# A change to a kernel

A Trainium2 kernel in raw Bass. Each change is traced through the code before it is run; then its result is given, and at the end why.

## The inputs

From the reference program:

~~~python
D_MODEL = 2048
BATCH = 1
SEQ = 512
DEPTH = 1
D_M = D_MODEL
N_M_HEADS = 8
M_V_DIM = D_M // N_M_HEADS
M_QK_DIM = M_V_DIM // 2
D_QK = N_M_HEADS * M_QK_DIM
D_G = D_MODEL
N_G_HEADS = 8
G_DIM = D_G // N_G_HEADS
D_MIX = D_M + D_G
CHUNK = 128
CONV_W = 4
EPS = 1e-6
COL_SIZES = (D_QK, D_QK, D_M, D_M, D_M, N_M_HEADS, N_M_HEADS, D_G, D_G, D_G)
D_IN = sum(COL_SIZES)
_first_inputs = first_inputs
_narrow_inputs = first_inputs
DEPTH_2 = 2
N_META = 16
D_MIX_2 = D_MODEL
CONV_W_2 = D_MIX_2 // 4
CONV_K = 31
HEAD_DIM = 64
N_HEADS = (D_MIX_2 // 2) // HEAD_DIM
N_KV = 4
GROUP = N_HEADS // N_KV
ATT_W = N_HEADS * HEAD_DIM
KV_W = N_KV * HEAD_DIM
WINDOW = 128
BLOCK = 128
ROT_DIM = HEAD_DIM // 4
ROPE_THETA = 500000.0
LRU_W = D_MIX_2 // 4
LRU_HEADS = 8
LRU_HEAD_DIM = LRU_W // LRU_HEADS
LRU_CONV_K = 4
LRU_C = 8.0
IN_WIDTHS = (CONV_W_2, CONV_W_2, CONV_W_2,
             ATT_W, KV_W, KV_W, ATT_W,
             LRU_W, LRU_W)
IN_TOTAL = sum(IN_WIDTHS)
LN_EPS = 1e-5
def setup_inputs(seed=0):
    out = dict(first_inputs(seed))
    for name, value in second_inputs(seed + 1).items():
        if name != "x":
            out[name + "_2"] = value
    return out
def setup_inputs(seed=0):
    import zlib
    import numpy as np
    out = dict(_drawn_inputs(seed))
    spreads = {}
    factors = {'ln_in_g_2': 2.855,
     'conv_dw_b_2': 8.0,
     'conv_ln_g_2': 52.567,
     'conv_ln_b_2': 53.044,
     'conv_pw_b_2': 38.531,
     'attn_sinks_2': 47.819,
     'lru_conv_b_2': 7.919,
     'lru_ba_2': 196.26,
     'lru_bx_2': 64.0,
     'ln_in_b_2': 3.76}
    for name, (base, spread) in spreads.items():
        noise = np.random.default_rng([zlib.crc32(name.encode()), seed]).standard_normal(out[name].shape)
        drawn = base * np.exp(spread * noise) if base else spread * noise
        out[name] = __import__('jax').numpy.asarray(drawn.astype(out[name].dtype))
    for name, factor in factors.items():
        out[name] = (out[name] * factor).astype(out[name].dtype)
    return out
~~~

## The kernel

This version passes the check below. Parts that the changes do not touch are left out, as marked.

~~~python
from contextlib import ExitStack
import numpy as np
import concourse.bass as bass
from concourse import mybir
F32 = mybir.dt.float32
F32R = mybir.dt.float32r
ACT = mybir.ActivationFunctionType
ALU = mybir.AluOpType
AX = mybir.AxisListType
ds = bass.ds
P = 128
D = 2048
KT = D // P
# ... lines 14 to 26 left out
L = NM + S
LH = L // 2
LAYERS = 2
CW = D // 4
CT = CW // P
# ... lines 32 to 34 left out
GROUP = 4
NH = NKV * GROUP
BLK = 128
LN_EPS = 1e-5
ALPHA = (2.0 * LAYERS) ** 0.25
RTAPS = 4
# ... lines 41 to 52 left out
U_LAYER = U_OUT_G + 8
N_LAYER = 29
O_K, O_V, O_GRP, O_CG, O_PW, O_OUT = 0, 1, 2, 18, 20, 21
Y_ATT, Y_LRU, Y_CONV = 0, 8, 12
K_IDENT, K_ONES, K_TRI, K_ROT = 0, P, 2 * P, 3 * P
K_MASK0 = 4 * P
K_MASK = K_MASK0 + NM + BLK
K_CAUS = K_MASK + NM + 2 * BLK
K_COS = K_CAUS + NM
K_SIN = K_COS + L
K_ALL = K_SIN + L
PR_NORM, PR_CONVW, PR_CONVB, PR_MNORM, PR_FINAL = 0, 16, 80, 96, 112
# ... lines 65 to 72 stand in the diff
def program(nc, a, out):
    consts = a["shape_constants"]
    x_t = nc.dram_tensor("x_feature_major", (P, KT, S), F32, kind="Internal").ap()
    x_res = nc.dram_tensor("residual_stream", (P, KT, L), F32, kind="Internal").ap()
    gate_rows = nc.dram_tensor("gate_rows", (H, 2, S), F32, kind="Internal").ap()
    w_in = a["w_in"].rearrange("(k p) n -> p k n", p=P)
    w_out = a["w_out"].rearrange("(k p) n -> p k n", p=P)
    w_in2 = a["w_in_2"].rearrange("l (k p) n -> p (l k) n", p=P)
    w_out2 = a["w_out_2"].rearrange("l (k p) n -> p (l k) n", p=P)
    w_pw = a["conv_pw_w_2"].rearrange("l (k p) n -> p (l k) n", p=P)
    x_nat = a["x"].rearrange("o (i p) d -> p (o i) d", p=P)
    out_nat = out.rearrange("o (i p) d -> p (o i) d", p=P)
    with ExitStack() as ctx:
        base = (nc.sbuf_base + 31) // 32 * 32
        limit = nc.sbuf_top
        class Region:
            def __init__(self, at):
                self.at = at
            def take(self, name, shape, dt=F32):
# ... lines 92 to 94 left out
                t = nc.alloc_sbuf_tensor_at(name, shape, dt, offset=self.at)
                self.at += (size + 31) // 32 * 32
                assert self.at <= limit, (name, self.at - limit)
                return t
        r0 = Region(base)
        ps = ctx.enter_context(nc.psum_tensor("ps", [P, 8, 512], F32))
        xh = r0.take("x_high", [P, KT, L], F32R)
        xl = r0.take("x_low", [P, KT, L], F32R)
        wh = r0.take("w_high", [P, 4, 4, 256], F32R)
        wl = r0.take("w_low", [P, 4, 4, 256], F32R)
        raw = r0.take("w_raw", [P, 4, 4, 256])
        ident = r0.take("ident", [P, P])
        ones = r0.take("ones", [P, P])
# ... lines 108 to 114 stand in the diff
        r1 = Region(big)
        yg = r1.take("y_g", [P, KT, S])
        ym_at = r1.at
        ym = r1.take("y_m", [P, KT, S])
        acc = nc.alloc_sbuf_tensor_at("acc", [P, KT, S], F32, offset=ym_at)
        work = r1.at
        xs = nc.alloc_sbuf_tensor_at("x_scaled", [P, ST, D], F32, offset=big)
        xn = nc.alloc_sbuf_tensor_at("x_natural", [P, ST, D], F32, offset=ym_at)
        rp = Region(work)
        stage = rp.take("x_stage", [P, 4, S])
        prow = rp.take("par_rows", [P, 2, P])
        ra = Region(ym_at)
# ... lines 127 to 137 left out
        assert ra.at <= work
# ... lines 139 to 152 left out
        pj_at = rc.at
        pj = rc.take("p_tiles", [P, 5 * 256])
        sq = nc.alloc_sbuf_tensor_at("square", [P, 2, S], F32, offset=pj_at)
        rd = nc.alloc_sbuf_tensor_at("recip_bc", [P, S], F32, offset=rc.at)
# ... lines 157 to 162 left out
        res = r2.take("residual", [P, KT, L])
        y2_at = r2.at
        y2 = r2.take("y_layer", [P, KT, L])
        work2 = r2.at
        rr = Region(big)
        krw = nc.alloc_sbuf_tensor_at("k_raw", [P, 2, L], F32, offset=big)
# ... lines 169 to 174 left out
        shape_at = rr.at
# ... lines 176 to 183 left out
        assert rr.at <= y2_at, rr.at - y2_at
        chi = nc.alloc_sbuf_tensor_at("c_high", [P, CT, L], F32R, offset=big)
        clo = nc.alloc_sbuf_tensor_at("c_low", [P, CT, L], F32R, offset=big + CT * L * 4)
        cgt = nc.alloc_sbuf_tensor_at("c_gate_silu", [P, CT, L], F32, offset=big + 2 * CT * L * 4)
        prow2 = nc.alloc_sbuf_tensor_at("par_rows_layer", [P, 2, P], F32, offset=work2)
# ... lines 189 to 195 left out
        rx = rw.take("rx_raw", [P, RTAPS + L])
        cacc = rw.take("c_partial", [P, L])
        wa = nc.alloc_sbuf_tensor_at("w_a_diag", [P, P], F32, offset=tri_at)
        wx = rw.take("w_x_diag", [P, P])
        half = (4 * (NM + 2 * BLK) + NM) * 4
        assert 2 * L * 4 <= half
        rcv = nc.alloc_sbuf_tensor_at("r_conv", [P, L], F32, offset=work2)
        rga = nc.alloc_sbuf_tensor_at("r_gate_a", [P, L], F32, offset=work2 + L * 4)
        rgx = nc.alloc_sbuf_tensor_at("r_gate_x", [P, L], F32, offset=work2 + half)
        rth = nc.alloc_sbuf_tensor_at("r_tanh", [P, L], F32, offset=work2 + half + L * 4)
        rgs = t1
        rn = Region(ro.at)
        mnat = nc.alloc_sbuf_tensor_at("meta_natural", [NM, D], F32, offset=rn.at)
        lrb = rn.take("norm_scale_bc", [P, L])
# ... lines 210 to 215 left out
        ssum = rn.take("rms_square_sum", [P, L])
        csq = nc.alloc_sbuf_tensor_at("c_square", [P, CT, L], F32, offset=big + 3 * CT * L * 4)
        outn = nc.alloc_sbuf_tensor_at("out_natural", [P, 4, ST, D // 4], F32, offset=big)
# ... lines 219 to 226 left out
        xh_done = sem("xh_done")
# ... lines 228 to 244 left out
        acc_in, tmp_used, meta_in, meta_tr, meta_ok = (
            sem("acc_in"), sem("tmp_used"), sem("meta_in"), sem("meta_tr"), sem("meta_ok"))
        ln_local, ln_mean, mu_ok, ln_m2, ln_mm, ln_rt, ln_sub, ln_t, y_full = (
            sem("ln_local"), sem("ln_mean"), sem("mu_ok"), sem("ln_m2"), sem("ln_mm"), sem("ln_rt"), sem("ln_sub"),
            sem("ln_t"), sem("y_full"))
# ... lines 250 to 257 left out
        c_taken, rw_in, r_conved, r_mm, r_act, r_act2, r_w, r_sqrt, lru_done, pads_ok = (
            sem("c_taken"), sem("rw_in"), sem("r_conved"), sem("r_mm"), sem("r_act"), sem("r_act2"), sem("r_w"), sem("r_sqrt"),
            sem("lru_done"), sem("pads_ok"))
# ... lines 261 to 271 left out
        plr = lambda c, n: pl[:, c // P, c % P:c % P + n]
        plc = lambda c: pl[:, c // P, c % P:c % P + 1]
# ... lines 274 to 276 left out
        def _(sp):
# ... lines 278 to 303 left out
            with sp.Fori(0, LAYERS) as l:
# ... lines 305 to 320 left out
                load(U + O_PW, lambda j, r: w_pw[:, ds(CT * l + r.start, 2), j * P:(j + 1) * P], wide=P)
                with sp.Fori(0, 8) as d:
                    load(U + O_OUT + d, lambda j, r: w_out2[:, ds(KT * l + (4 * j + CT) % KT + r.start, r.stop - r.start),
# ... lines 324 to 330 left out
        def _(pool):
# ... lines 332 to 353 left out
            pool.wait_ge(gr_stored, 16)
            pool.wait_ge(yg_done, H)
            with pool.Fori(0, H) as h:
                pool.wait_ge(h_ready, h)
                pool.dma_start(bc[:], gate_rows[ds(h, 1)].squeeze(0).partition_broadcast(P)).then_inc(bc_in, 16)
            pool.wait_ge(x_ready, 2 * KT)
            for i in range(4):
                pool.wait_ge(x_stored[i], 16 * KT // 4)
            pool.dma_start(acc[:], x_t).then_inc(acc_in, 16)
            pool.dma_start(mnat[:], a["meta_tokens_2"]).then_inc(meta_in, 16)
            def norm(n):
# ... lines 365 to 373 stand in the diff
                        w = a[name].rearrange("l h i j -> i (l h) j")
                        for o in range(2):
                            pool.dma_start(m[o * HD:(o + 1) * HD, o * HD:(o + 1) * HD].unsqueeze(1),
                                           w[:, ds(8 * l + 2 * g + o, 1), :]).then_inc(rw_in, 16)
                    G = NKV * l + g
                    A = NH * l + GROUP * g
                    W3 = NM + 2 * BLK
                    ct = y2[:, ds(Y_CONV + g, 1), :].squeeze(1)
                    def normed(i):
                        pool.drain()
                        pool.wait_ge(att_sum, A + i + 1)
# ... lines 385 to 391 left out
                    def taps(a0, a1):
                        for j in range(a0, a1):
                            wj = pl[:, 0, ds(CT * j + g, 1)].broadcast_to([P, L])
# ... lines 395 to 400 left out
                                ins = pool.tensor_tensor(ct, ct, t1[:], ALU.add)
                        return ins
                    pool.drain()
                    pool.wait_ge(res_out, 16 * l + 16)
                    pool.wait_ge(evac, 2 * (U_LAYER + N_LAYER * l + O_GRP + 4 * g + 1) + 2)
                    pool.tensor_tensor(cra[:, TAPS - 1:], cra[:, TAPS - 1:], agt[:, 0, :], ALU.mult).then_inc(c_gated, 1)
                    normed(0)
                    taps(0, 3)
                    normed(1)
                    taps(3, 6)
                    normed(2)
# ... lines 412 to 418 stand in the diff
                wc = slice(m * P, (m + 1) * P)
                pe.matmul(dst, wh[:, j, kt, wc], xh[:, k, tok], start=first, stop=False)
                pe.matmul(dst, wh[:, j, kt, wc], xl[:, k, tok], start=False, stop=False)
                return pe.matmul(dst, wl[:, j, kt, wc], xh[:, k, tok], start=False, stop=last)
            def three_t(dst, k, tok, j, kt, first, last):
                pe.matmul(dst, xh[:, k, tok], wh[:, j, kt, :], start=first, stop=False)
                pe.matmul(dst, xl[:, k, tok], wh[:, j, kt, :], start=False, stop=False)
                return pe.matmul(dst, xh[:, k, tok], wl[:, j, kt, :], start=False, stop=last)
            def begin(U, m):
                if not (isinstance(U, int) and U == 0):
                    pe.wait_ge(evac, 2 * U + m - 1)
# ... lines 430 to 550 left out
                last = pe.transpose(ps[:, 5, d * NM:(d + 1) * NM], mnat[:, d * P:(d + 1) * P], ident[0:NM, 0:NM])
            last.then_inc(meta_tr, 1)
            with pe.Fori(0, 8) as d:
                unit(U_OUT_G + d, 2 * KT)
            def sum_features(src, n, bank):
                for d in range(n):
                    for q in range(2):
                        last = pe.matmul(ps[:, bank + q, 0:LH], ones[:], src(d)[:, q * LH:(q + 1) * LH],
                                         start=(d == 0), stop=(d == n - 1))
                return last
            def norm(n):
                pe.wait_ge(ln_local, n + 1)
# ... lines 563 to 571 stand in the diff
                pe.wait_ge(pl_in, 16 * 12 * (l + 1))
                pe.transpose(ps[:, 4, 0:P], prow2[:, 0, :], ident[:])
                pe.transpose(ps[:, 5, 0:ROWS_L2], prow2[0:ROWS_L2, 1, :], ident[0:ROWS_L2, 0:ROWS_L2]).then_inc(pl_tr, 1)
                unit_tokens(U + O_V, fill, 0, [
                    [(ps[:, i // 2, i % 2 * 256:(i % 2 + 1) * 256], NM + i * P) for i in range(ST)],
                    [(ps[:, 2, 0:256], 0)]])
                with pe.Fori(0, NKV) as g:
                    V = U + O_GRP + 4 * g
                    G = NKV * l + g
                    A = NH * l + GROUP * g
                    def rotate(t):
                        if t == 0:
# ... lines 584 to 655 left out
                    def recur(t):
# ... lines 657 to 662 left out
                        for q in range(2):
                            last = pe.matmul(ps[:, 4 + q, 0:LH], (wa, wx)[t][:], rcv[:, q * LH:(q + 1) * LH],
                                             start=True, stop=True)
                        last.then_inc(r_mm, 1)
                    def behind(first):
                        def hook(n):
                            n += first
# ... lines 670 to 685 left out
                def c_mean():
# ... lines 687 to 689 left out
                    sum_features(lambda d: y2[:, Y_CONV + d, :], CT, 4).then_inc(cn_mean, 1)
                def c_var():
                    pe.wait_ge(cn_sq, CT * (l + 1))
                    sum_features(lambda d: csq[:, d, :], CT, 6).then_inc(cn_mm, 1)
                unit(U + O_CG, fill, wide=True, hook=lambda n: c_mean() if n == 6 else None)
                unit(U + O_CG + 1, fill, wide=True, hook=lambda n: c_var() if n == 0 else None)
                pe.wait_ge(c_ready, CT * (l + 1))
                pe.wait_ge(cn_rt, l + 1)
                pe.wait_ge(evac, 2 * (U + O_PW))
                for t in range(CT):
                    pe.wait_ge(lo_ready, 4 * (U + O_PW) + t + 1)
                    for k in range(CT):
                        for q in range(2):
                            tok = slice(q * LH, (q + 1) * LH)
                            dst = ps[:, 2 * t + q, 0:LH]
                            first = pe.matmul(dst, wh[:, t, k, 0:P], chi[:, k, tok], start=(k == 0), stop=False)
                            if t == k == q == 0:
                                first.then_inc(pass0_done, 1)
                            pe.matmul(dst, wh[:, t, k, 0:P], clo[:, k, tok], start=False, stop=False)
                            last = pe.matmul(dst, wl[:, t, k, 0:P], chi[:, k, tok], start=False, stop=(k == CT - 1))
# ... lines 710 to 716 stand in the diff
                    pe.wait_ge(y_full, LAYERS * KT + d + 1)
                    if k == 0 and q >= 2:
                        pe.wait_ge(fin_act, 2 * q - 2)
                        pe.wait_ge(fin_dve, 2 * q - 2)
                    for i in range(ST):
                        last = pe.transpose(ps[:, 4 * (q % 2) + i, k * P:(k + 1) * P], y2[:, d, NM + i * P:NM + (i + 1) * P], ident[:])
                last.then_inc(fin_tr, 1)
        @block.scalar
        def _(act):
            def high(U, j):
                act.wait_ge(raw_full[j], 32 * U + 32)
                if not (isinstance(U, int) and U == 0):
                    act.wait_ge(piece_used, 4 * U - 3 + j)
                act.activation(wh[:, j], raw[:, j], ACT.Copy).then_inc(hi_ready, 1)
# ... lines 731 to 735 left out
            def take(U, m, dst, src, fn=ACT.Copy, **kw):
# ... lines 737 to 742 left out
            act.sem_inc(x_ss, 1)
            for j in range(4):
                high(0, j)
            act.wait_ge(par_tr, 1)
            act.activation(par[:, 0, :], ps[:, 0, 0:P], ACT.Copy)
            act.activation(par[:, 1, 0:ROWS1], ps[:, 1, 0:ROWS1], ACT.Copy).then_inc(par_ok, 1)
            act.wait_ge(x_var, 1)
            act.activation(small[:, 8:12], small[:, 4:8], ACT.Sqrt).then_inc(x_sd, 1)
            for d in range(KT):
# ... lines 752 to 754 left out
                act.activation(stage[:, d % 4, :], ps[:, 4 + d % 4, :], ACT.Copy).then_inc(tr_raw_free, 1)
            act.drain()
            for d in range(KT):
                act.wait_ge(tr_sc, d + 1)
                act.activation(xh[:, d, 0:S], ps[:, 4 + d % 4, :], ACT.Copy, scale=par[:, 0, PR_NORM + d:PR_NORM + d + 1])\
                   .then_inc(xh_done, 1)
            take(0, 0, li[:], ps[0:H, 0, :], ACT.Identity, bias=small[0:H, 60:61])
            for j in range(4):
                high(1, j)
            take(0, 1, xf[:], ps[0:H, 1, :], ACT.Identity, bias=small[0:H, 61:62])
# ... lines 765 to 769 left out
            act.activation(wst[:].rearrange("p h t -> p (h t)"), ps[:, 4:6, :].rearrange("p a n -> p (a n)"), ACT.Copy)\
               .then_inc(wst_ok, 1)
            act.wait_ge(rs_mm, 1)
            act.activation(rsb[:].rearrange("p h t -> p (h t)"), ps[:, 6:8, :].rearrange("p a n -> p (a n)"), ACT.Copy)\
# ... lines 774 to 776 left out
            with act.Fori(0, H) as h:
                U = U_SGU + 3 * h
                act.wait_ge(vn_ready, h)
                for m in range(2):
                    take(U, m, vg[:, 2 * m:2 * m + 2, :], ps[:, m, :].rearrange("p (a n) -> p a n", a=2), ACT.Gelu_apprx_tanh)
                    if m == 0:
                        for j in range(4):
                            high(U + 1, j)
                act.wait_ge(a_var, h + 1)
                act.activation(small[:, 52:56], small[:, 48:52], ACT.Sqrt).then_inc(a_sd, 1)
                act.wait_ge(ug_used, h)
                for m in range(2):
                    take(U + 1, m, ug[:, m, :], ps[:, m, :], ACT.Gelu_apprx_tanh)
                    if m == 0:
                        for j in range(4):
                            high(U + 2, j)
                act.wait_ge(yg_done, h)
                for m in range(2):
                    take(U + 2, m, zg[:, m, :], ps[:, m, :], ACT.Silu)
                    if m == 0:
                        for j in range(4):
                            high(U + 3, j)
            act.wait_ge(at_tr, 1)
            act.activation(at[:].rearrange("p i h -> p (i h)"), ps[:, 6, 0:ST * H], ACT.Copy).then_inc(at_ok, 1)
            act.wait_ge(yg_done, H)
            act.drain()
            with act.Fori(0, H) as h:
                U = U_MLSTM + 4 * h
                def silu(t, n, col):
                    act.wait_ge(cq_done, 2 * h + n)
                    act.activation(t[:], t[:], ACT.Silu, bias=par[:, 0, ds(col + h, 1)]).then_inc(qk_ready, 1)
# ... lines 808 to 810 left out
                for j in range(4):
                    high(U + 1, j)
# ... lines 813 to 820 left out
                for j in range(4):
                    high(U + 2, j)
                take(U + 1, 1, vv[:, 2:4, :], ps[:, 1, :].rearrange("p (a n) -> p a n", a=2))
                take(U + 2, 0, og[:, 0, :], ps[:, 0, :], ACT.Sigmoid)
                high(U + 3, 0)
                act.wait_ge(pv_m, h + 1)
                act.activation(rd[:], ps[:, 6, :], ACT.Abs).then_inc(den_abs, 1)
                for j in range(1, 4):
                    high(U + 3, j)
                act.wait_ge(h_ready, h + 1)
                act.activation(sq[:], ym[:, ds(2 * h, 2), :], ACT.Square).then_inc(sq_ready, 1)
                take(U + 2, 1, og[:, 1, :], ps[:, 1, :], ACT.Sigmoid)
# ... lines 833 to 835 left out
                act.activation(rd[:], ps[:, 7, :], ACT.Sqrt, scale=1.0 / DV, bias=small[:, 62:63]).then_inc(rms_rt, 1)
                for j in range(4):
                    high(U + 4, j)
                act.wait_ge(zz_used, 2 * h + 1)
                take(U + 3, 1, zz[:], ps[:, 1, :], ACT.Silu)
            def fill_piece(j, src, wide):
                for k in (4 * j, 4 * j + 2):
                    act.activation(xh[:, k:k + 2, 0:wide], src[:, k:k + 2, 0:wide], ACT.Copy).then_inc(xh_done, 2)
# ... lines 844 to 847 left out
            for half_, U0 in ((0, U_OUT_M), (1, U_OUT_G)):
                with act.Fori(0, 7) as d:
                    for m in range(2):
                        act.wait_ge(tmp_used, 16 * half_ + 2 * d + m + 1)
                        take(U0 + d, m, tmp[:, m, :], ps[:, m, :])
                        if m == 0:
                            for j in range(4):
                                high(U0 + d + 1, j)
                act.wait_ge(tmp_used, 16 * half_ + 15)
                take(U0 + 7, 0, tmp[:, 0, :], ps[:, 0, :])
                if half_ == 0:
                    for j in range(4):
                        high(U_OUT_G, j)
                        fill_piece(j, yg, S)
                act.wait_ge(tmp_used, 16 * half_ + 16)
                take(U0 + 7, 1, tmp[:, 1, :], ps[:, 1, :])
                if half_ == 0:
                    act.wait_ge(meta_tr, 1)
                    act.wait_ge(x_ready, 3 * KT)
# ... lines 867 to 895 stand in the diff
                    act.dma_start(prow2[row % P:row % P + n, row // P, :], v[ds(l, 1)].squeeze(0)).then_inc(pl_in, 16)
                    row += n
                act.dma_start(small[:, 0:NH], a["attn_sinks_2"][ds(l, 1)].squeeze(0).partition_broadcast(P)).then_inc(sink_in, 16)
                for m in range(2):
                    take(U + O_K, m, two(krw[:, m, :]), halves(2 * m))
                    if m == 0:
                        for j in range(4):
                            high(U + O_V, j)
                act.wait_ge(pl_tr, l + 1)
                act.activation(pl[:, 0, :], ps[:, 4, 0:P], ACT.Copy)
                act.activation(pl[:, 1, 0:ROWS_L2], ps[:, 5, 0:ROWS_L2], ACT.Copy).then_inc(pl_ok, 1)
                act.drain()
                act.activation(small[:, 41:45], plr(PL_LAM, CT), ACT.Abs)
# ... lines 909 to 911 left out
                for j in range(4):
                    high(U + O_V + 1, j)
# ... lines 914 to 916 left out
                act.wait_ge(pads_ok, 1)
                with act.Fori(0, NKV) as g:
# ... lines 919 to 921 left out
                    def exps(i):
                        act.wait_ge(att_max, A + i + 1)
                        w = NM + 2 * BLK
                        for n in range(ST):
                            p = pb[:, i % 2, n * w:n * w + (w if n else NM + BLK)]
                            act.activation(p, p, ACT.Exp, bias=small[:, 21 + n:22 + n], accum_out=small[:, 26 + n:27 + n])
                        p = pb[0:NM, i % 2, 4 * w:4 * w + NM]
                        act.activation(p, p, ACT.Exp, bias=small[0:NM, 25:26], accum_out=small[0:NM, 30:31])
                        act.activation(small[:, 31:36], small[:, 21:26], ACT.Exp,
                                       bias=small[:, ds(GROUP * g + i, 1)]).then_inc(att_exp, 1)
                    def turned(i, n):
                        act.wait_ge(pt_done, 4 * A + 4 * i + n + 1)
                        if n == 0:
                            act.activation(ptm[:], ps[0:NM, 6, 3 * BLK:3 * BLK + NM], ACT.Copy)
                        if n == 1 and i % 2:
                            act.wait_ge(o_taken, 2 * G + i // 2)
                            act.activation(mo[:], ps[:, 6, 3 * BLK + 2 * NM:3 * BLK + 3 * NM], ACT.Copy)
                        act.activation(pts[:, n % 2, :], ps[:, 6, 0:3 * BLK], ACT.Copy).then_inc(pt_evac, 1)
                    def gate(t, dst, b):
                        act.wait_ge(r_mm, 2 * G + t + 1)
                        act.activation(two(dst[:]), halves(4), ACT.Sigmoid, bias=pl[:, 1, ds(b - P + g, 1)]).then_inc(r_act, 1)
                    act.wait_ge(rope_done, 3 * G)
                    take(V, 0, two(qrw[:, 0, :]), halves(0))
                    high(V + 1, 0)
                    high(V + 1, 1)
                    high(V + 1, 2)
                    take(V, 1, two(qrw[:, 1, :]), halves(2))
                    high(V + 1, 3)
                    act.wait_ge(pv_done, A)
                    act.activation(vgr[:], v2[:, :, ds(HD * g, HD)], ACT.Copy).then_inc(vgr_ready, 1)
# ... lines 952 to 954 left out
                    high(V + 2, 0)
                    high(V + 2, 1)
                    high(V + 2, 2)
                    exps(0)
                    act.wait_ge(o_taken, 2 * G)
                    take(V + 1, 1, two(agt[:, 0, :]), halves(2), ACT.Sigmoid)
                    high(V + 2, 3)
# ... lines 962 to 968 left out
                    high(V + 3, 0)
                    turned(1, 0)
                    high(V + 3, 1)
                    turned(1, 1)
                    high(V + 3, 2)
                    exps(2)
                    turned(1, 2)
                    take(V + 2, 1, two(agt[:, 1, :]), halves(2), ACT.Silu)
                    high(V + 3, 3)
                    turned(1, 3)
                    turned(2, 0)
                    turned(2, 1)
                    exps(3)
                    turned(2, 2)
                    take(V + 3, 0, two(rx[:, RTAPS - 1:RTAPS - 1 + L]), halves(0))
                    turned(2, 3)
                    high(V + 4, 0)
                    turned(3, 0)
# ... lines 987 to 992 stand in the diff
                    high(V + 4, 3)
                    gate(1, rgx, PL_BX)
                    act.wait_ge(c_part, G + 1)
                    take(V + 3, 1, two(rgs[:]), halves(2), ACT.Silu)
                    act.drain()
                    act.activation(rth[:], rga[:], ACT.Tanh, scale=small[:, ds(49 + g, 1)])
                    act.drain()
                    act.activation(rga[:], rga[:], ACT.Exp, scale=small[:, ds(45 + g, 1)]).then_inc(r_act2, 1)
                    act.wait_ge(r_w, G + 1)
                    act.activation(rth[:], rth[:], ACT.Sqrt).then_inc(r_sqrt, 1)
                act.wait_ge(lru_done, NKV * (l + 1))
                C = U + O_CG
                take(C, 0, two(cgt[:, 0, :]), halves(0), ACT.Silu)
                for j in range(3):
                    high(C + 1, j)
                for d in range(CT):
                    act.wait_ge(cn_c, CT * l + d + 1)
                    act.activation(csq[:, d, :], y2[:, Y_CONV + d, :], ACT.Square).then_inc(cn_sq, 1)
                high(C + 1, 3)
                take(C, 1, two(cgt[:, 1, :]), halves(2), ACT.Silu)
                act.wait_ge(cn_mm, l + 1)
                act.activation(two(lrb[:]), halves(6), ACT.Sqrt, scale=1.0 / CW, bias=small[:, 63:64]).then_inc(cn_rt, 1)
                for d in range(CT):
                    act.wait_ge(cn_t, CT * l + d + 1)
                    act.activation(y2[:, Y_CONV + d, :], y2[:, Y_CONV + d, :], ACT.Silu, bias=pl[:, 1, PL_CLB - P + d:PL_CLB - P + d + 1])
                    act.drain()
                    act.activation(chi[:, d, :], y2[:, Y_CONV + d, :], ACT.Copy).then_inc(cn_hi, 1)
                take(C + 1, 0, two(cgt[:, 2, :]), halves(0), ACT.Silu)
                for j in range(4):
                    high(C + 2, j)
                    if j < 3:
                        fill_piece(j, y2, L)
                take(C + 1, 1, two(cgt[:, 3, :]), halves(2), ACT.Silu)
                act.wait_ge(c_ready, CT * (l + 1))
                W = U + O_PW
                for t in range(CT):
                    act.wait_ge(piece_used, 4 * W + t + 1)
                    ins = act.activation(two(y2[:, Y_CONV + t, :]), halves(2 * t), ACT.Identity,
                                         bias=pl[:, 1, PL_PWB - P + t:PL_PWB - P + t + 1])
# ... lines 1032 to 1034 left out
                    act.sem_inc(pw_done, 1)
                    high(W + 1, t)
                for t in range(CT):
                    act.wait_ge(y_conv, CT * l + t + 1)
                    act.activation(xh[:, Y_CONV + t, :], y2[:, Y_CONV + t, :], ACT.Copy).then_inc(xh_done, 1)
                act.wait_ge(res_out, 16 * (l + 1))
                for c in range(4):
                    act.dma_start(res[:, 4 * c:4 * c + 4, :], x_res[:, 4 * c:4 * c + 4, :]).then_inc(res_in[c], 16)
                def out_unit(d, more):
                    for m in range(2):
                        act.wait_ge(tmp_used, 32 + KT * l + 2 * d + m + 1)
                        take(U + O_OUT + d, m, two(tmp2[:, m, :]), halves(2 * m))
                        if m == 0 and more:
                            for j in range(4):
                                high(U + O_OUT + d + 1, j)
# ... lines 1050 to 1056 stand in the diff
                    act.activation(outn[:, q, i, :], ps[:, 4 * (q % 2) + i, :], ACT.Copy).then_inc(fin_act, 1)
        @block.vector
        def _(dve):
            def low(U, j):
                dve.wait_ge(hi_ready, 4 * U + j + 1)
                dve.tensor_tensor(wl[:, j], raw[:, j], f(wh[:, j]), ALU.subtract).then_inc(lo_ready, 1)
            def lows(U, js=range(4)):
                for j in js:
                    low(U, j)
            def log1p(w, q, p, z):
                dve.tensor_scalar(w, z, 2.0, None, ALU.add)
                dve.drain()
# ... lines 1069 to 1082 left out
            dve.memset(small[:, 63:64], LN_EPS)
# ... lines 1084 to 1091 left out
            lows(0)
            dve.wait_ge(par_ok, 1)
            for d in range(KT):
                dve.wait_ge(xh_done, d + 1)
                dve.scalar_tensor_tensor(xl[:, d, 0:S], ps[:, 4 + d % 4, :], par[:, 0, PR_NORM + d:PR_NORM + d + 1],
                                         f(xh[:, d, 0:S]), ALU.mult, ALU.subtract).then_inc(x_ready, 1)
            lows(1)
# ... lines 1099 to 1115 left out
            with dve.Fori(0, H) as h:
                U = U_SGU + 3 * h
                lows(U + 1)
# ... lines 1119 to 1134 left out
                for c in range(2):
                    dve.scalar_tensor_tensor(svr[:, c, :], rsb[:, ds(h, 1), :].squeeze(1), par[:, 1, ds(PR_SGUB - P + 2 * h + c, 1)],
# ... lines 1137 to 1139 left out
                for c in range(2):
                    last = dve.scalar_tensor_tensor(sv[:, c, :].rearrange("p (n t) -> p n t", t=P),
                                                    ps[:, 4 + c, :].rearrange("p (n t) -> p n t", t=P),
                                                    par[:, 1, ds(PR_SGUW - P + 2 * h + c, 1)],
                                                    svr[:, c:c + 1, :].broadcast_to([P, ST, P]), ALU.mult, ALU.add)
                last.then_inc(sv_done, 1)
                lows(U + 2)
# ... lines 1147 to 1149 left out
                lows(U + 3)
# ... lines 1151 to 1155 left out
            with dve.Fori(0, H) as h:
                U = U_MLSTM + 4 * h
                def conv(dst, col):
                    dve.tensor_scalar(dst[:], cr[:, 0:S], par[:, 0, ds(PR_CONVW + col + h, 1)], None, ALU.mult)
                    dve.drain()
                    for j in range(1, 4):
                        ins = dve.scalar_tensor_tensor(dst[:], cr[:, j:j + S], par[:, 0, ds(PR_CONVW + 16 * j + col + h, 1)],
# ... lines 1163 to 1169 left out
                lows(U + 1)
# ... lines 1171 to 1175 left out
                for j in range(ST):
                    dve.tensor_scalar(pj[:, shift[j]:shift[j] + S - j * P], bc[:, 0, j * P:S], at[:, j, ds(h, 1)], 0.0,
# ... lines 1178 to 1185 left out
                lows(U + 2)
                low(U + 3, 0)
# ... lines 1188 to 1194 left out
                lows(U + 3, range(1, 4))
# ... lines 1196 to 1201 left out
                lows(U + 4)
# ... lines 1203 to 1207 left out
                for c in range(2):
                    y = ym[:, ds(2 * h + c, 1), :].squeeze(1)
                    last = dve.scalar_tensor_tensor(y, y, par[:, 0, ds(PR_MNORM + 2 * h + c, 1)], og[:, c, :], ALU.mult, ALU.mult)
                last.then_inc(ym_done, 1)
            def fill_piece(j, src, wide, base):
                for k in (4 * j, 4 * j + 2):
                    dve.wait_ge(xh_done, base + k + 2)
                    dve.tensor_tensor(xl[:, k:k + 2, 0:wide], src[:, k:k + 2, 0:wide], f(xh[:, k:k + 2, 0:wide]), ALU.subtract)\
                       .then_inc(x_ready, 2)
            def spread(k):
                dve.drain()
                dve.tensor_tensor(dif[:], k, res[:, 0, :], ALU.subtract)
# ... lines 1220 to 1225 left out
            dve.memset(small[:, 59:60], LN_EPS * EPS)
            dve.memset(dsum[:], 0.0)
            dve.memset(dsqs[:], 0.0)
            dve.memset(ssum[:, NM:L], 0.0)
            dve.memset(ssum[:, 0:NM], (1.0 - EPS) * D / P)
# ... lines 1231 to 1233 left out
            for half_, U0 in ((0, U_OUT_M), (1, U_OUT_G)):
                def add(d, m):
# ... lines 1236 to 1239 left out
                    if half_:
                        dve.drain()
                        r = res[:, ds(k, 1), :].squeeze(1)
                        dve.tensor_scalar(r[:, NM:L], dst, par[:, 0, ds(PR_FINAL + k, 1)], None, ALU.mult)
                        dve.tensor_tensor(dsq[:, NM:L], dst, dst, ALU.mult)
                        dve.drain()
                        dve.tensor_tensor(ssum[:, NM:L], ssum[:, NM:L], dsq[:, NM:L], ALU.add)
# ... lines 1247 to 1249 left out
                else:
                    dve.wait_ge(meta_ok, 1)
                lows(U0 + 1)
                for m in range(2):
                    add(0, m)
                with dve.Fori(1, 7) as d:
                    lows(U0 + d + 1)
                    for m in range(2):
                        add(d, m)
                if half_ == 0:
                    for j in range(4):
                        low(U_OUT_G, j)
# ... lines 1262 to 1274 stand in the diff
                dve.wait_ge(mu_ok, n + 1)
                dve.tensor_tensor(dif[:], dif[:], mub[:], ALU.subtract)
                dve.drain()
# ... lines 1278 to 1307 stand in the diff
                dve.wait_ge(lam_exp, l + 1)
                z, w, q, p = small[:, 41:45], small[:, 45:49], small[:, 49:53], small[:, 53:57]
                log1p(w, q, p, z)
                dve.tensor_scalar(z, plr(PL_LAM, CT), -1.0, 0.0, ALU.mult, ALU.max)
                dve.drain()
                dve.scalar_tensor_tensor(z, p, 2.0, z, ALU.mult, ALU.add)
                dve.drain()
                dve.tensor_scalar(w, z, -8.0, None, ALU.mult)
                dve.tensor_scalar(q, z, 8.0, None, ALU.mult).then_inc(sp_ok, 1)
                dve.wait_ge(shape_in, 16 * (l + 1))
                dve.wait_ge(sink_in, 16 * (l + 1))
                dve.wait_ge(res_out, 16 * (l + 1))
                lows(U + O_V + 1)
                with dve.Fori(0, NKV) as g:
# ... lines 1322 to 1347 left out
                    def taps(a0, a1):
# ... lines 1349 to 1351 left out
                        for j in range(a0, a1):
                            wj = pl[:, 0, ds(CT * j + g, 1)]
                            if j == PTAPS:
                                dve.tensor_scalar(cacc[:], cra[:, j:j + L], wj, pl[:, 0, ds(PL_DWB + g, 1)], ALU.mult, ALU.add)
# ... lines 1356 to 1358 left out
                    def attended(c):
                        dve.wait_ge(pv_done, A + 2 * c + 2)
                        dve.wait_ge(evac, 2 * (V + 2) + c + 1)
                        y = y2[:, ds(Y_ATT + 2 * g + c, 1), :].squeeze(1)
# ... lines 1363 to 1374 left out
                    lows(V + 1)
# ... lines 1376 to 1380 left out
                    low(V + 2, 0)
                    scored(0, 2)
                    low(V + 2, 1)
                    scored(0, 3)
                    low(V + 2, 2)
                    scored(1, 0)
                    summed(0)
                    low(V + 2, 3)
# ... lines 1389 to 1397 left out
                    low(V + 3, 0)
                    scored(2, 2)
                    low(V + 3, 1)
                    taps(13, 14)
                    scored(2, 3)
                    low(V + 3, 2)
                    scored(3, 0)
                    summed(2)
                    low(V + 3, 3)
# ... lines 1407 to 1417 left out
                    rwc = lambda j: pl[:, 1, ds(PL_RW - P + CT * j + g, 1)]
                    dve.tensor_scalar(rcv[:], rx[:, 0:L], rwc(0), pl[:, 1, ds(PL_RB - P + g, 1)], ALU.mult, ALU.add)
                    for j in range(1, RTAPS):
# ... lines 1421 to 1423 left out
                    low(V + 4, 0)
                    taps(17, 18)
                    low(V + 4, 1)
                    taps(18, 19)
                    low(V + 4, 2)
                    taps(19, 20)
                    low(V + 4, 3)
# ... lines 1431 to 1446 left out
                    dve.tensor_tensor(y2[:, ds(Y_LRU + g, 1), :].squeeze(1), rth[:], rgs[:], ALU.mult).then_inc(lru_done, 1)
                    taps(24, TAPS)
                    dve.wait_ge(c_part, G + 1)
                    ct = y2[:, ds(Y_CONV + g, 1), :].squeeze(1)
                    dve.tensor_tensor(ct, ct, cacc[:], ALU.add).then_inc(c_taken, 1)
                C = U + O_CG
                yc = lambda d: y2[:, Y_CONV + d, :]
                dve.drain()
                lows(C + 1, range(3))
                dve.wait_ge(cn_mean, l + 1)
                for d in range(CT):
                    dve.scalar_tensor_tensor(two(yc(d)), halves(4), -1.0 / CW, two(yc(d)), ALU.mult, ALU.add).then_inc(cn_c, 1)
                low(C + 1, 3)
                dve.wait_ge(cn_rt, l + 1)
                dve.reciprocal(lrb[:], lrb[:])
                dve.drain()
                for d in range(CT):
                    dve.scalar_tensor_tensor(yc(d), yc(d), plc(PL_CLG + d), lrb[:], ALU.mult, ALU.mult).then_inc(cn_t, 1)
                for d in range(CT):
                    dve.wait_ge(cn_hi, CT * l + d + 1)
                    dve.tensor_tensor(clo[:, d, :], yc(d), f(chi[:, d, :]), ALU.subtract).then_inc(c_ready, 1)
                for j in range(4):
                    low(C + 2, j)
                    if j < 3:
                        fill_piece(j, y2, L, norm_fill(l) + KT)
# ... lines 1472 to 1477 stand in the diff
                        dve.wait_ge(evac, 2 * (C + 1) + 2)
                    dve.tensor_tensor(yc(t), yc(t), cgt[:, t, :], ALU.mult).then_inc(y_conv, 1)
                    low(W + 1, t)
                for t in range(CT):
                    dve.wait_ge(xh_done, norm_fill(l) + KT + Y_CONV + t + 1)
                    dve.tensor_tensor(xl[:, Y_CONV + t, :], yc(t), f(xh[:, Y_CONV + t, :]), ALU.subtract).then_inc(x_ready, 1)
                def add(d, m):
                    dve.wait_ge(evac, 2 * (U + O_OUT + d) + m + 1)
                    dst = res[:, ds(2 * d + m, 1), :].squeeze(1)
                    dve.scalar_tensor_tensor(dst, dst, ALPHA, tmp2[:, m, :], ALU.mult, ALU.add).then_inc(tmp_used, 1)
                    spread(dst)
                for c in range(4):
                    dve.wait_ge(res_in[c], 16 * (l + 1))
                lows(W + 2)
                for m in range(2):
                    add(0, m)
                with dve.Fori(1, 7) as d:
                    lows(U + O_OUT + d + 1)
                    for m in range(2):
# ... lines 1497 to 1503 stand in the diff
                    dve.tensor_copy(outn[:, q, i, :], ps[:, 4 * (q % 2) + i, :]).then_inc(fin_dve, 1)
def shape_constants():
    c = np.zeros((P, K_ALL), np.float32)
    i = np.arange(P)
    c[:, K_IDENT:K_IDENT + P] = np.eye(P)
    c[:, K_ONES:K_ONES + P] = 1.0
    c[:, K_TRI:K_TRI + P] = i[:, None] <= i[None, :]
    half = HD // 4 // 2
    for o in (0, HD):
        for d in range(half):
            c[o + half + d, K_ROT + o + d] = -1.0
# ... lines 1515 to 1530 left out
NAMES = ["x", "norm_w", "w_in", "conv_w", "conv_b", "b_igate", "b_fgate", "mlstm_norm_w", "sgu_norm_w", "sgu_norm_b",
         "w_spatial", "b_spatial", "w_out", "final_norm_w", "meta_tokens_2", "ln_in_g_2", "ln_in_b_2", "w_in_2",
         "conv_dw_w_2", "conv_dw_b_2", "conv_ln_g_2", "conv_ln_b_2", "conv_pw_w_2", "conv_pw_b_2", "attn_sinks_2",
         "lru_conv_w_2", "lru_conv_b_2", "lru_wa_2", "lru_ba_2", "lru_wx_2", "lru_bx_2", "lru_lambda_2", "w_out_2",
         "ln_post_g_2", "ln_post_b_2"]
# ... lines 1536 to 1547 left out
~~~

## The check

Each version is built for the chip and then run in the instruction-level simulator with its race detector on. The run must end, and the outputs must be finite and agree with the reference within bounds. A version can fail by a data race, a semaphore race, a deadlock, NaN or inf, wrong values, a read of memory that it has not written, or a refusal by the build. The simulator fills memory that was never written with NaN and refuses most reads of bytes that still belong to an earlier tile. The race detector takes semaphore waits and drains, with what follows from them, as order. Queue order serves between TensorE's matmuls and transposes, except in the row-tile case below; on another engine it does not order a compute instruction's write after an earlier compute instruction's read, whatever the distance. It also counts as data races, when nothing orders them, two engines on one PSUM bank and 32-partition quadrant, reads included; two matmuls from different row tiles of one tiling mode into one bank and quadrant; and two Pool instructions in which different Q7 cores both read or both write the same 16 partitions, the cores being counted from each operand's start partition. A wait on an engine's compute instruction covers its earlier compute instructions. Most reads of SBUF or PSUM bytes last written under another tensor's name are refused, padding included.

## Change 1, to the kernel above

~~~diff
--- before.py
+++ after.py
@@ -65,8 +65,9 @@
 PR_SGUW, PR_SGUB, PR_LNG, PR_LNB = 128, 144, 160, 176
 PL_DW, PL_DWB = 0, TAPS * CT
 PL_CLG, PL_CLB, PL_PWB = 128, 132, 136
-PL_RW, PL_RB, PL_BA, PL_BX, PL_LAM = 140, 156, 160, 164, 168
-PL_PG, PL_PB = 172, 188
+PL_RW, PL_RB = 140, 156
+PL_PG, PL_PB = PR_LNG, PR_LNB
+PL_BA, PL_BX, PL_LAM = 192, 196, 200
 PL_END = 204
 ROWS1, ROWS_L2 = 64, PL_END - P
 LOG1P = [1.0 / (2 * n + 1) for n in range(9)]
@@ -108,7 +109,7 @@
         tri_at = r0.at
         tri = r0.take("tri", [P, P])
         par = r0.take("par", [P, 2, P])
-        pl = nc.alloc_sbuf_tensor_at("par_layer", [P, 2, P], F32, offset=r0.at - 2 * P * 4)
+        pl = par
         small = r0.take("small", [P, 64])
         at = r0.take("a_t", [P, ST, H])
         big = r0.at
@@ -365,9 +366,9 @@
                 pool.wait_ge(mu_ok, n + 1)
                 for d in range(KT):
                     pool.tensor_tensor(res[:, d, :], res[:, d, :], mub[:], ALU.subtract).then_inc(ln_sub, 1)
-            norm(0)
-            pool.wait_ge(pads_ok, 1)
             with pool.Fori(0, LAYERS) as l:
+                norm(l)
+                pool.wait_ge(pads_ok, 1)
                 with pool.Fori(0, NKV) as g:
                     pool.wait_ge(r_mm, 2 * NKV * l + 2 * g)
                     for m, name in ((wa, "lru_wa_2"), (wx, "lru_wx_2")):
@@ -412,7 +413,7 @@
                     taps(6, PTAPS).then_inc(c_part, 1)
                     normed(3)
                 pool.drain()
-                norm(l + 1)
+            norm(LAYERS)
         @block.tensor
         def _(pe):
             def three(dst, k, w, tok, m, j, kt, first, last):
@@ -563,9 +564,8 @@
                 sum_features(lambda d: dif[:], 1, 4).then_inc(ln_mean, 1)
                 pe.wait_ge(ln_m2, n + 1)
                 sum_features(lambda d: dsqs[:], 1, 6).then_inc(ln_mm, 1)
-            pe.wait_ge(meta_ok, 1)
-            norm(0)
             with pe.Fori(0, LAYERS) as l:
+                norm(l)
                 U = U_LAYER + N_LAYER * l
                 fill = (4 + 2 * l) * KT - KT
                 unit(U + O_K, fill, wide=True)
@@ -710,7 +710,7 @@
                     last.then_inc(piece_used, 1)
                 with pe.Fori(0, 8) as d:
                     unit(U + O_OUT + d, fill + KT, wide=True)
-                norm(l + 1)
+            norm(LAYERS)
             for q in range(4):
                 for k in range(4):
                     d = 4 * q + k
@@ -867,29 +867,34 @@
                     act.drain()
                     act.activation(res[:, :, 0:NM], ps[:, 5, 0:KT * NM].rearrange("p (d n) -> p d n", n=NM), ACT.Copy)\
                        .then_inc(meta_ok, 1)
-            def norm(n, b, eps):
-                act.activation(small[:, 58:59], eps, ACT.Sqrt)
+            def norm(n, U=None):
+                eps = small[:, 59:60]
+                act.activation(small[:, 58:59], small[:, 63:64], ACT.Sqrt)
                 act.wait_ge(ln_mean, n + 1)
                 act.activation(two(mub[:]), halves(4), ACT.Copy, scale=1.0 / P).then_inc(mu_ok, 1)
+                if U is not None:
+                    high(U, 0)
                 act.wait_ge(ln_mm, n + 1)
                 act.activation(two(lrb[:]), halves(6), ACT.Sqrt, scale=1.0 / D, bias=eps).then_inc(ln_rt, 1)
+                if U is not None:
+                    for j in range(1, 4):
+                        high(U, j)
                 for d in range(KT):
                     act.wait_ge(ln_t, KT * n + d + 1)
-                    act.activation(y2[:, d, :], res[:, d, :], ACT.Identity, bias=b(d)).then_inc(y_full, 1)
-                    act.drain()
-                    act.activation(xh[:, d, :], y2[:, d, :], ACT.Copy).then_inc(xh_done, 1)
-            norm(0, lambda d: par[:, 1, PR_LNB - P + d:PR_LNB - P + d + 1], small[:, 59:60])
+                    act.activation(y2[:, d, :], res[:, d, :], ACT.Identity, bias=plc(PL_PB + d)).then_inc(y_full, 1)
+                    if U is not None:
+                        act.drain()
+                        act.activation(xh[:, d, :], y2[:, d, :], ACT.Copy).then_inc(xh_done, 1)
             with act.Fori(0, LAYERS) as l:
                 U = U_LAYER + N_LAYER * l
-                for j in range(4):
-                    high(U, j)
+                norm(l, U)
                 act.wait_ge(x_ready, 4 * KT + 2 * KT * l)
                 act.dma_start(x_res, y2[:]).then_inc(res_out, 16)
                 act.dma_start(kshape[:], consts[:, K_ROT:K_ALL]).then_inc(shape_in, 16)
                 row = 0
                 for name, n in (("conv_dw_w_2", TAPS * CT), ("conv_dw_b_2", CT), ("conv_ln_g_2", CT), ("conv_ln_b_2", CT),
-                                ("conv_pw_b_2", CT), ("lru_conv_w_2", RTAPS * CT), ("lru_conv_b_2", CT), ("lru_ba_2", CT),
-                                ("lru_bx_2", CT), ("lru_lambda_2", CT), ("ln_post_g_2", KT), ("ln_post_b_2", KT)):
+                                ("conv_pw_b_2", CT), ("lru_conv_w_2", RTAPS * CT), ("lru_conv_b_2", CT), ("ln_post_g_2", KT),
+                                ("ln_post_b_2", KT), ("lru_ba_2", CT), ("lru_bx_2", CT), ("lru_lambda_2", CT)):
                     v = a[name]
                     v = (v.rearrange("l j (t p) -> l (j t) p", p=P) if len(v.shape) == 3
                          else v.rearrange("l (t p) -> l t p", p=P))
@@ -987,6 +992,7 @@
                     high(V + 4, 1)
                     turned(3, 1)
                     high(V + 4, 2)
+                    act.activation(small[:, 58:59], small[:, 63:64], ACT.Sigmoid)
                     turned(3, 2)
                     gate(0, rga, PL_BA)
                     turned(3, 3)
@@ -1050,7 +1056,7 @@
                 with act.Fori(0, 7) as d:
                     out_unit(d, True)
                 out_unit(7, False)
-                norm(l + 1, lambda d: plc(PL_PB + d), small[:, 63:64])
+            norm(LAYERS)
             for q in range(4):
                 act.wait_ge(fin_tr, q + 1)
                 for i in range(2):
@@ -1262,13 +1268,13 @@
                         fill_piece(j, yg, S, 2 * KT)
                 for m in range(2):
                     add(7, m)
-            def norm(n, g, first=False):
+            def norm(n, U=None):
                 dve.drain()
                 dve.scalar_tensor_tensor(dif[:], dsum[:], 1.0 / KT, res[:, 0, :], ALU.mult, ALU.add).then_inc(ln_local, 1)
                 dve.tensor_tensor(dsq[:], dsum[:], dsum[:], ALU.mult)
                 dve.drain()
                 dve.scalar_tensor_tensor(dsqs[:], dsq[:], -1.0 / KT, dsqs[:], ALU.mult, ALU.add)
-                if first:
+                if U is not None:
                     dve.drain()
                     dve.scalar_tensor_tensor(dsqs[:], ssum[:], LN_EPS, dsqs[:], ALU.mult, ALU.add)
                 dve.drain()
@@ -1278,30 +1284,36 @@
                 dve.scalar_tensor_tensor(dsq[:], dif[:], float(KT), dif[:], ALU.mult, ALU.mult)
                 dve.drain()
                 dve.tensor_tensor(dsqs[:], dsqs[:], dsq[:], ALU.add).then_inc(ln_m2, 1)
+                if U is not None:
+                    low(U, 0)
                 dve.drain()
                 dve.wait_ge(ln_rt, n + 1)
                 dve.reciprocal(lrb[:], lrb[:])
                 dve.drain()
-                for d in range(KT + 2):
+                for d in range(KT + 2 if U is not None else KT):
                     if d < KT:
                         dve.wait_ge(ln_sub, KT * n + d + 1)
-                        dve.scalar_tensor_tensor(res[:, d, :], res[:, d, :], g(d), lrb[:], ALU.mult, ALU.mult).then_inc(ln_t, 1)
-                    if d >= 2:
+                        dve.scalar_tensor_tensor(res[:, d, :], res[:, d, :], plc(PL_PG + d), lrb[:], ALU.mult, ALU.mult).then_inc(ln_t, 1)
+                    if U is not None and d in (4, 6, 8):
+                        low(U, d // 2 - 1)
+                    if U is not None and d >= 2:
                         e = d - 2
                         dve.wait_ge(xh_done, norm_fill(n) + e + 1)
                         dve.tensor_tensor(xl[:, e, :], y2[:, e, :], f(xh[:, e, :]), ALU.subtract).then_inc(x_ready, 1)
             norm_fill = lambda n: (3 + 2 * n) * KT
-            norm(0, lambda d: par[:, 1, PR_LNG - P + d:PR_LNG - P + d + 1], first=True)
             dve.drain()
+            dve.memset(small[:, 16:41], 1.0)
             dve.memset(wa[:], 0.0)
             dve.memset(wx[:], 0.0)
-            dve.memset(small[:, 16:41], 1.0)
             dve.drain()
             dve.sem_inc(pads_ok, 1)
             dve.sem_inc(s_taken, 2)
             with dve.Fori(0, LAYERS) as l:
                 U = U_LAYER + N_LAYER * l
-                lows(U)
+                norm(l, U)
+                dve.drain()
+                dve.memset(small[:, 59:60], LN_EPS)
+                dve.drain()
                 lows(U + O_V)
                 dve.memset(cra[:, 0:TAPS - 1], 0.0)
                 dve.memset(rx[:, 0:RTAPS - 1], 0.0).then_inc(zeros_ok, 1)
@@ -1472,6 +1484,7 @@
                 W = U + O_PW
                 dve.memset(dsum[:], 0.0)
                 dve.memset(dsqs[:], 0.0)
+                dve.memset(ssum[:], 0.0)
                 for t in range(CT):
                     dve.wait_ge(pw_done, CT * l + t + 1)
                     if t == CT - 1:
@@ -1497,7 +1510,7 @@
                         add(d, m)
                 for m in range(2):
                     add(7, m)
-                norm(l + 1, lambda d: plc(PL_PG + d))
+            norm(LAYERS)
             for q in range(4):
                 dve.wait_ge(fin_tr, q + 1)
                 for i in range(2, 4):
~~~

### Trace

1. Hunks in order.
 - Constants: `PL_PG, PL_PB = PR_LNG, PR_LNB` (160, 176); BA/BX/LAM move to 192/196/200.
 - `pl = par` replaces an alias allocation.
 - Pool: `norm(0)` and the pads wait enter the loop, and `norm(l + 1)` becomes `norm(l)` at the head plus `norm(LAYERS)` after it.
 - PE: the same move, and `pe.wait_ge(meta_ok, 1)` is removed.
 - ACT: `norm(n, U=None)` uses `small[:, 59:60]` as eps, interleaves `high(U, j)`, and skips `xh` and the drains when U is None. The DMA row order changes.
 - ACT: a dummy Sigmoid writes `small[:, 58:59]`.
 - DVE: `norm(n, U=None)` interleaves `low`, and the `ssum` term applies in every loop trip. The pads memsets now come before norm(0), `small[:, 59:60]` is rewritten, and `ssum` is zeroed per layer.

2. Parameter rows. The DMA list accumulates dw 0..123, dwb 124..127, clg 128, clb 132, pwb 136, RW 140..155, RB 156..159. Then post_g is 160..175, post_b 176..191, BA 192, BX 196, LAM 200..203, with PL_END 204. Each start equals its constant. ROWS_L2 = 76 covers column 75 of half 1, and no piece crosses a 128-row border (160 % 128 = 32). `plc(160 + d)` is `par[:, 1, 32 + d]`; ROWS1 = 64 loads columns 0..63, so `ln_in_g` and `ln_in_b` lie there before layer 0's load.

3. Is `pl = par` the same memory? The old offset was `r0.at - 2 * P * 4` right after par's 1024 bytes, so the bytes match, and one name now covers both uses. norm(0) reads the first parameters. ACT's `act.activation(pl[:, 0, :], ...)` of layer 0 comes after its `norm(0, U)`, which waited for all `ln_t`. Those DVE instructions follow the PR_FINAL reads, so those reads are covered too. norm(1) reads layer 0's post parameters and norm(2) layer 1's, as before. ACT's own bias reads are followed by `act.drain()` before the overwrite.

4. PE's lost `meta_ok` wait. PE's norm starts with `pe.wait_ge(ln_local, n + 1)`. DVE's `ln_local` comes after its own `dve.wait_ge(meta_ok, 1)` in half 1, so ACT's read of bank 5 precedes PE's write of bank 5 by transitivity.

5. Can the weight interleave lock up? For l = 0, ACT does mu_ok and then `high(U, 0)`, which needs raw_full and piece_used of unit U-1; PE finished that unit before norm. It then waits for ln_mm. DVE issues ln_m2 and then `low(U, 0)`, needing hi_ready 4U+1, which ACT gives without waiting for ln_mm. PE answers ln_m2, then ACT gives ln_rt and high 1..3, none of which needs a new DVE result. DVE's lows fall at d = 4, 6, 8, giving j = 1, 2, 3; with j = 0 that is four, in order. At d = 2 DVE waits for xh of e = 0, which ACT makes after ln_t 1. At d = 16, 17 only the xl subtractions remain. No cycle appears; trip l = 1 has the same order. The SP loads' exact waits are left out, but `load` itself is untouched.

6. Counts. xh_done and x_ready gain KT each in norms 0 and 1 as `norm_fill` requires, and ACT's `x_ready >= 4 * KT + 2 * KT * l` sits after its norm. The final norm drops both; the printed code after it waits only on `y_full`, fin_act, fin_dve and fin_tr. y_full reaches 48 = LAYERS * KT + 16.

7. ACT's part of the final norm has no drain, and `outn` lies over `res`. Can ACT overwrite `res` that its own earlier activation still reads? Queue order does not settle this. outn quarter q covers bytes 8192q to 8192q+8191, and res d covers 2112d to 2112d+2111. Quarter 0 touches d = 0..3, quarter 1 d = 3..7, quarter 2 d = 7..11, quarter 3 d = 11..15. ACT and DVE write quarter q after `fin_tr >= q + 1`, for which PE waited for y_full through d = 4q+3, raised by the very activations that read `res`. Every quarter is therefore covered, and DVE's in-place updates are covered through ln_t.

8. eps. norm(0) reads LN_EPS*EPS in column 59, matching the old argument. DVE's memset to LN_EPS follows its wait on ln_rt, so ACT's read has completed. ACT's next read waits for ln_mm, which descends from a later DVE ln_m2 after `dve.drain()`. Norms 1 and 2 see LN_EPS, the former value of column 63.

9. The dummy activations write column 58. Each group has drains after the Sigmoid (before the Tanh), and norm's Sqrt lies beyond further drains. Column 63 was set early and is still needed unchanged by `cn_rt`. The Trainium skill says switching table sets costs time; the result of the dummy is unused in the printed code.

10. `ssum` in norm(1). It is zeroed beside `dsum` and `dsqs` after the conv normalisation, and then read as `ssum * LN_EPS` = 0, so the value is neutral. Could something rewrite it before the read? `mub`, `dif`, `dsum`, `dsq` and `dsqs` were live together with it in the old norm(0), and `lrb` is written only after `ln_mm`, behind the read. `ssum` is a later take of region rn, which starts at `ro.at`. At the memset DVE has already passed c_part and pv_done of all groups, and a `dve.drain()` after its last lru_done, so those working tiles are finished. No printed user conflicts.

11. Memsets before norm(0). `wa` over tri was dead already, and columns 16:41 are not touched by norm. `wx` is in region rw; does it share bytes with the norm buffers? The old code ran norm(1) between layers and still relied on the zeros in wx, so none of lrb, mub, dif, dsum, dsq, dsqs overlaps it. Only `ssum` was formerly dead after the memset. Now wx is cleared while ssum holds live sums, and ssum is zeroed again in each layer. The base of rw and the takes before ssum are left out, so the distance cannot be formed; no printed line shows an overlap. This remains open.

12. Early `pads_ok` and `s_taken`. Pool waits for pads_ok after norm(l); DVE's increment needs nothing from norm, so no cycle. PE's attention work in banks 4..7 still follows units needing lo_ready and xl from norm(l), so ACT's bank reads for mub and lrb are over. `pads_ok` stays at 1, which serves trip 2 as well.

13. Rewritten `rx` and `cra` pads remain inside the loop after norm, as before, so a norm buffer over them is harmless.

14. Weighing: semaphores, parameters, eps and the outn overlay close. The riskiest new access is ACT's undrained write of `outn` over `res`, closed by `pe.wait_ge(y_full, LAYERS * KT + d + 1)`. The residual doubt is the unseen placement of `ssum` against `wx`, which would show as a refused read or wrong values. The forecast is a pass.

Verdict before the run: it passes the check (chance of passing: 77 in 100).

### Result

The version passed the check.

## Why change 1 passed

A near version read memory that it had not written, or went out of bounds:

~~~text
RuntimeError: Attempt to read data for sbuf tensor par_layer_58 (id: 15) accessed memory that's potentially conflicting with
  - par_57 (line 96, 
~~~

From that version to this one:

~~~diff
--- before.py
+++ after.py
@@ -110,5 +110,5 @@
         tri = r0.take("tri", [P, P])
         par = r0.take("par", [P, 2, P])
-        pl = nc.alloc_sbuf_tensor_at("par_layer", [P, 2, P], F32, offset=r0.at - 2 * P * 4)
+        pl = par
         small = r0.take("small", [P, 64])
         at = r0.take("a_t", [P, ST, H])
@@ -1304,5 +1304,8 @@
             dve.drain()
             dve.memset(small[:, 16:41], 1.0)
+            dve.memset(wa[:], 0.0)
+            dve.memset(wx[:], 0.0)
             dve.drain()
+            dve.sem_inc(pads_ok, 1)
             dve.sem_inc(s_taken, 2)
             with dve.Fori(0, LAYERS) as l:
@@ -1311,8 +1314,5 @@
                 dve.drain()
                 dve.memset(small[:, 59:60], LN_EPS)
-                dve.memset(wa[:], 0.0)
-                dve.memset(wx[:], 0.0)
-                dve.drain()
-                dve.sem_inc(pads_ok, 1)
+                dve.drain()
                 lows(U + O_V)
                 dve.memset(cra[:, 0:TAPS - 1], 0.0)
~~~

The rule comes from the check's statement: most reads of bytes last written under another tensor's name are refused.

The change gives all three norms one pair of operands, `plc(PL_PG + d)` and `plc(PL_PB + d)`, with `PL_PG, PL_PB = PR_LNG, PR_LNB`. At norm(0) those bytes still hold the first parameters, written by `act.activation(par[:, 1, 0:ROWS1], ...)`. With `pl = par` the write and the read carry one name.

The near version kept `pl = nc.alloc_sbuf_tensor_at("par_layer", ...)` over the same 1024 bytes. Its message names a read of `par_layer_58` conflicting with `par_57`. The instruction is not given. The likely one is DVE's `scalar_tensor_tensor` in norm(0), since ACT's bias read waits for `ln_t`.

The kernel before the change also had the alias. There norm(0) read through `par[:, 1, PR_LNG - P + d:...]`, and `pl` was read only after layer 0's activations had written it under that name.

Values also hold: post_g and post_b are loaded to rows 160 and 176, so norm(1) and norm(2) find their layer's parameters there. The address is equal in both versions, so the refusal concerns the name; a chip run of the near version is not run.

The trace in hindsight. Step 3 decided it: "one name now covers both uses" is the fact the near version lacked, and step 2 showed that columns 32 to 63 of half 1 are loaded before norm(0). Step 14 ranked the `outn` overlay above this, although the separate name was the place that broke. The overlay arithmetic recounts correctly: 8192 bytes a quarter, 2112 a `res` row, row 4q+3 last. Its premise that `res` starts at `big` rests on left-out lines. Step 11's open doubt, `ssum` against `wx`, rested on left-out addresses; the pass settles it for the simulator. Steps 10 and 12 also leaned on unseen tile addresses and score code.

To carry over. When a change merges code paths so that one operand expression reads bytes written at different times, check under which tensor name those bytes were last written at the first read. Most reads through an alias at the same address are refused by this checker when the bytes were last written under the other name; the alias itself is not.
